# A change to a kernel

A Trainium2 kernel in raw Bass. Each change is traced through the code before it is run; then its result is given, and at the end why.

## The inputs

From the reference program:

~~~python
D_MODEL = 2048
BATCH = 1
SEQ = 256
DEPTH = 1
HEAD_DIM = 128
N_HEADS = D_MODEL // HEAD_DIM
N_HEADS_SB = N_HEADS // 2
N_HEADS_DIL = N_HEADS - N_HEADS_SB
D_SB = N_HEADS_SB * HEAD_DIM
D_DIL = N_HEADS_DIL * HEAD_DIM
QKV_WIDTH = 3 * (D_SB + D_DIL)
DILATED_BRANCHES = ((128, 1), (512, 4), (2048, 16))
QUERY_BLOCK = 128
D_FF = 5504
CONV_WIDTH = 3
ROPE_THETA = 10000.0
RMS_EPS = 1e-6
MIX_WIDTH = D_MODEL
LRU_WIDTH = MIX_WIDTH // 2
GMLP_WIDTH = MIX_WIDTH - LRU_WIDTH
IN_WIDTH = 2 * LRU_WIDTH + 2 * GMLP_WIDTH
LRU_HEADS = 8
LRU_HEAD_DIM = LRU_WIDTH // LRU_HEADS
CONV_WIDTH_2 = 4
CONV_LEFT = 2
LRU_C = 8.0
GMLP_HEADS = 8
GMLP_HEAD_DIM = GMLP_WIDTH // GMLP_HEADS
CHUNK = 128
PEER_HEADS = 8
PEER_KEYS = 128
PEER_EXPERTS = PEER_KEYS * PEER_KEYS
PEER_TOPK = 16
PEER_QDIM = 256
PEER_HALF = PEER_QDIM // 2
PEER_BLOCK = 128
EPS = 1e-6
_drawn_inputs = setup_inputs
def setup_inputs(seed=0):
    out = dict(first_inputs(seed))
    for name, value in second_inputs(seed + 1).items():
        if name != "x":
            out[name + "_2"] = value
    return out
def setup_inputs(seed=0):
    import zlib
    import numpy as np
    out = dict(_drawn_inputs(seed))
    spreads = {}
    factors = {'mix_norm_g_2': 3.428,
     'lru_b_a_2': 32.302,
     'lru_b_x_2': 8.0,
     'gmlp_ln_g_2': 35.243,
     'gmlp_ln_b_2': 38.586,
     'ffn_norm_g_2': 30.168,
     'final_norm_g_2': 8.019,
     'conv_b_2': 2.908,
     'gmlp_b_s_2': 3.747}
    for name, (base, spread) in spreads.items():
        noise = np.random.default_rng([zlib.crc32(name.encode()), seed]).standard_normal(out[name].shape)
        drawn = base * np.exp(spread * noise) if base else spread * noise
        out[name] = __import__('jax').numpy.asarray(drawn.astype(out[name].dtype))
    for name, factor in factors.items():
        out[name] = (out[name] * factor).astype(out[name].dtype)
    return out
~~~

## The kernel

This version passes the check below. Parts that the changes do not touch are left out, as marked.

~~~python
import concourse.bass as bass
from concourse import mybir
import numpy as np
F32 = mybir.dt.float32
F32R = mybir.dt.float32r
U32 = mybir.dt.uint32
F16 = mybir.dt.float16
ALU = mybir.AluOpType
ACT = mybir.ActivationFunctionType
AX = mybir.AxisListType
D = 2048
T = 256
TS = 42
TD = T - TS
# ... lines 15 to 23 left out
RANGES = [(0, 43), (43, 86), (86, 128)]
NI = 43
# ... lines 26 to 44 left out
for _a, _b in RANGES:
# ... lines 46 to 55 left out
LO_COUNT, _n = [], {True: 0, False: 0}
for _u in range(NP // 2):
    _n[on_pool(_u)] += 1
    LO_COUNT.append((_n[False], _n[True]))
UPQ, QQ = 4, 2
GROUPS = 128 // TS
GP = GROUPS * TS
ROWS = -(-128 // GROUPS)
NROW = 2 * ROWS
PLACES = [P_U[r] + 4 + 10 * k for r in (1, 2) for k in range((16, 15)[r - 1])]
PLACES += [P_VV[r] + (12, 3, 3)[r] + int((3.0, 3.2, 3.4)[r] * k) for r in range(3) for k in range((52, 51, 39)[r])]
SLOT = {p - P_U[0]: k for k, p in enumerate(sorted(PLACES))}
assert len(SLOT) == 2 * NROW + 1
def half(tb):
    return slice(tb * 128, (tb + 1) * 128)
def quarter(fb):
    return slice(fb * 512, (fb + 1) * 512)
ATT = 16 * 8
class Mat:
    def __init__(self, at, name, kb, n=KC):
        self.hl = at(name, kb, [128, 2, n, T], F32R)
        self.h, self.l = self.hl[:, 0, :, :], self.hl[:, 1, :, :]
def build(nc, A, out):
    sems = {}
    def S(name):
        if name not in sems:
            sems[name] = nc.alloc_semaphore("s_" + name)
        return sems[name]
    def at(name, kb, shape, dt=F32):
        return nc.alloc_sbuf_tensor_at(name, shape, dt, offset=BASE + int(kb * KB))
    RA, RB, RC = 78, 110, 142
    x = at("x", 0, [128, 2, D])
    raw = [at(f"raw{i}", 16 + 8 * i, [128, 4, 512]) for i in range(NR)]
# ... lines 89 to 94 stand in the diff
    lv = at("lv", 74.625, [128, 96])
    lz = at("lz", 75.125, [128, 96])
    st = at("st", 75.5, [128, 256])
    eps, one = cst[:, 0:1], cst[:, 1:2]
    warm = at("warm", RB + 30, [128, 128])
    XA, XB = Mat(at, "XA", RA), Mat(at, "XB", RB)
    ps = nc.alloc_psum_tensor("ps", [128, 8, 512], F32)
    bank = [ps[:, i, :] for i in range(8)]
    gp = at("gp", RC, [128, D])
    tmp0 = at("tmpx", RB, [128, 2, D])
    vt = at("vt", RC, [128, 2, D])
    QK = at("QK", RC + 16, [128, 4, 2, T])
    am_sb = at("am_sb", RC + 24, [128, 384])
    am_dl = at("am_dl", RC + 25.5, [128, 384])
    mul_dl = at("mul_dl", RC + 27, [128, 384])
    cosT = at("cosT", RC + 28.5, [128, T])
    sinT = at("sinT", RC + 29.5, [128, T])
    tri = at("tri", RC + 30.5, [128, 128])
    ones = at("ones", RC + 31, [128, 128])
    tdl = [at(f"tdl{j}", RC + 32 + 2 * j, [128, 512]) for j in range(6)]
    tsb = [at(f"tsb{j}", RC + 44 + 2 * j, [128, 512]) for j in range(6)]
    g1 = at("g1", RC + 56, [128, D])
    fo = at("fo", RC, [128, 2, D])
    g2 = at("g2", RC + 24, [128, D])
    junk1 = at("junk", RC + 32, [128, 2, 512])
    junkx1, junkf1 = at("junkx", RC + 36, [128, 2, 512]), at("junkf", RC + 40, [128, 512])
    tmp1 = at("tmp2", RB, [128, 2, D])
    Y = Mat(at, "Y", RB, NF)
    up = [at(f"up{i}", RB + 94 + i, [128, T]) for i in range(3)]
    acc = [at(f"acc{i}", RB + 86 + i, [128, T]) for i in range(8)]
    fo2 = at("fo2", RA, [128, 2, D])
    g3 = at("g3", RA + 16, [128, D])
    g4 = at("g4", RA + 24, [128, D])
# ... lines 128 to 146 left out
    SG = -(-NI * TD // 8) / 32
    S_, G_ = at("S_", RB, [128, NI, TD]), at("G_", RB + SG, [128, NI, TD])
    hl = at("hl", RB, [128, 2, int(SG * 256)], F32R)[:, :, 0:NI * TD].rearrange("p a (i t) -> p a i t", t=TD)
    ah, al = hl[:, 0, :, :], hl[:, 1, :, :]
# ... lines 151 to 156 left out
    sel_ij = at("sel_ij", 73, [128, 2, TD, 2], F16)
    sel_g = at("sel_g", o + 5.375, [128, TD, 2, 2], F16)
    ioh = at("ioh", 72.625, [128, 128], F16)
    o = RB + 2 * SG
    HV = 7.0625
    hrep, vsum = at("hrep", o + HV, [128, D]), at("vsum", o + HV, [128, D])
    yT = [at("yT0", 8, [128, 8, TD]), at("yT1", o + HV + 8, [128, 8, TD])]
# ... lines 164 to 187 left out
    assert 73 * KB + 8 * TD <= 74.6875 * KB and 2 * TG * WI <= 0.75 * KB and 4 * TG * WI <= 1.375 * KB
    assert 5.375 * KB + 8 * TD <= HV * KB
    S_BUSY = int((SG - 16) * 256 / TD)
# ... lines 191 to 195 left out
    yE = at("yE", RB + 2 * SG, [128, 4, TD])
# ... lines 197 to 200 left out
    for a, b in RANGES:
# ... lines 202 to 212 left out
    def split_hi(e, g):
# ... lines 214 to 220 left out
        e.copy(hiR[:, r:r + 2, :], raw[n % NR][:, q:q + 2, :]).then_inc(S("hi"), 1)
# ... lines 222 to 233 left out
    def wide(e, g, q, X, dst, nt):
# ... lines 235 to 237 left out
        for j in range(4):
            k = 4 * q + j
            wh, wl = hi[:, j * 128:(j + 1) * 128], lo[:, j * 128:(j + 1) * 128]
            e.matmul(both, wh, X.hl[:, :, k, 0:nt], start=(k == 0), stop=False, skip_group_check=True)
            m = e.matmul(dst[:, 0:nt], wl, X.h[:, k, 0:nt], start=False, stop=(k == KC - 1), skip_group_check=True)
# ... lines 243 to 249 left out
            e.matmul(dst, wh, X.h[:, k, :], start=(k == 0), stop=False)
            e.matmul(dst, wh, X.l[:, k, :], start=False, stop=False)
            m = e.matmul(dst, wl, X.h[:, k, :], start=False, stop=(k == KC - 1))
        m.then_inc(S("piece"), 1)
    def moving(e, g, xh, xl, dsts, first, last):
        wait_piece(e, g)
        hi, lo = hiR[:, g % NQ, :], loR[:, g % NQ, :]
        for tb in range(2):
            ah_, al_ = xh[:, half(tb)], xl[:, half(tb)]
            e.matmul(dsts[tb], ah_, hi, start=first, stop=False)
            e.matmul(dsts[tb], ah_, lo, start=False, stop=False)
            m = e.matmul(dsts[tb], al_, hi, start=False, stop=last)
        m.then_inc(S("piece"), 1)
    norm_tmp = [tmp0, tmp1, tmp2, tmp3]
    norm_gain = [gp, g2, g4, g5]
    norm_load = [("gp", 32), ("g2", 16), ("ffn_const", 32), ("g5", 16)]
    norm_to = [XA, XA, XB, XA]
    norm_rs = [st[:, 4:6], st[:, 36:38], st[:, 68:70], st[:, 100:102]]
    def norm_bank(q, tb):
        return 4 + (2 * q + tb) % 4
    def dve_norm_scale(e, i, q):
        if q == 0:
            e.wait_ge(S(norm_load[i][0]), norm_load[i][1])
        for tb in range(2):
            if i in (1, 2):
                e.wait_ge(S("xb"), 8 * (i - 1) + 2 * q + tb + 1)
            e.scalar_tensor_tensor(norm_tmp[i][:, tb, quarter(q)], x[:, tb, quarter(q)], norm_rs[i][:, tb:tb + 1],
                                   norm_gain[i][:, quarter(q)], ALU.mult, ALU.mult).then_inc(S("ntmp"), 1)
    def pe_norm_turn(e, i, q):
        for tb in range(2):
            e.wait_ge(S("ntmp"), 8 * i + 2 * q + tb + 1)
            if q >= 2:
                e.wait_ge(S("nlo"), 8 * i + 2 * (q - 2) + tb + 1)
# ... lines 283 to 289 stand in the diff
            e.wait_ge(S("ntr"), 8 * i + 2 * q + tb + 1)
            e.copy(norm_to[i].h[:, 4 * q:4 * q + 4, half(tb)],
                   bank[norm_bank(q, tb)][:, :].rearrange("p (k t) -> p k t", k=4)).then_inc(S("nhi"), 1)
    def dve_norm_lo(e, i, q, tbs=(0, 1)):
        for tb in tbs:
            e.wait_ge(S("nhi"), 8 * i + 2 * q + tb + 1)
            e.tensor_tensor(norm_to[i].l[:, 4 * q:4 * q + 4, half(tb)],
                            bank[norm_bank(q, tb)][:, :].rearrange("p (k t) -> p k t", k=4),
                            norm_to[i].h[:, 4 * q:4 * q + 4, half(tb)].bitcast(F32),
                            ALU.subtract).then_inc(S("nlo"), 1)
    TURN_FIRST = [2, 1, 1, 2]
    TURN_AT = [{4: 2, 8: 3}, {2: 1, 6: 2, 10: 3}, {2: 1, 6: 2, 10: 3}, {2: 2, 4: 3}]
# ... lines 302 to 309 stand in the diff
            e.wait_ge(S("gp"), 32)
        for q in range(TURN_FIRST[i]):
            pe_norm_turn(e, i, q)
        pe_keep(e, i, 1, b)
    def pe_norm_next(e, i, n):
        if n in TURN_AT[i]:
            pe_norm_turn(e, i, TURN_AT[i][n])
    def act_root(e, n, ss):
        e.activation(ss[:, 2:4], ss[:, 0:2], ACT.Sqrt, bias=eps, scale=1.0 / D).then_inc(S("sqrt"), 1)
    def dve_root(e, n, ss):
        e.wait_ge(S("sqrt"), n + 1)
        e.reciprocal(ss[:, 4:6], ss[:, 2:4]).then_inc(S("rs"), 1)
        e.wait_ge(S("rs"), n + 1)
    def dve_sum_parts(e, n, col):
        e.reduce_sum(st[:, col + 8:col + 10], st[:, col:col + 8].rearrange("p (a b) -> p a b", a=2),
                     AX.X).then_inc(S("part"), 1)
    out_fo = [fo, fo2]
    out_gain = [g1, g3]
    out_load = [("att_const", ATT), ("ffn_const", 32)]
    out_junk = [junk1, junk2]
    out_col = [8, 40]
    out_banks = [[(0, 1), (2, 3), (0, 1), (2, 3)], [(6, 7), (0, 1), (2, 3), (4, 5)]]
    def dve_out_evac(e, i, fb, end):
        cs = quarter(fb)
        if fb == 0:
            e.wait_ge(S(out_load[i][0]), out_load[i][1])
        e.wait_ge(S("piece"), end)
        e.tensor_tensor(out_fo[i][:, 1, cs], bank[out_banks[i][fb][1]][:, :], out_gain[i][:, cs],
                        ALU.mult).then_inc(S("fo"), 1)
        e.wait_ge(S("fsq"), 8 * i + 2 * fb + 1)
        e.tensor_tensor(out_fo[i][:, 0, cs], bank[out_banks[i][fb][0]][:, :], out_gain[i][:, cs],
                        ALU.mult).then_inc(S("fo"), 1)
    def act_out_square(e, i, fb):
        for tb in range(2):
# ... lines 344 to 357 left out
        for tb in (1, 0):
# ... lines 359 to 365 left out
        for tb in (1, 0):
# ... lines 367 to 390 left out
        for tb in range(2):
# ... lines 392 to 394 left out
        for tb in range(2):
# ... lines 396 to 406 left out
        for tb in range(2):
# ... lines 408 to 442 left out
    def pe_attention(e, s):
        for h in range(8):
# ... lines 445 to 457 left out
            elif d == 11:
                e.wait_ge(S("dl_pr"), 2 * h + 2)
                for j in range(3):
                    m = e.transpose(bank[2][:, j * 128:(j + 1) * 128], tdl[3][:, j * 128:(j + 1) * 128], ident[:, :])
# ... lines 462 to 502 left out
    def act_attention(e, s):
        j, left = divmod(s - 4, 4)
        if left == 0 and 0 <= j < 32:
# ... lines 506 to 513 left out
            e.copy(QK[:, (2 * h + kind) % 4, a, :], bank[j % 2][:, T:2 * T]).then_inc(S("qk_part"), 1)
        for h in range(8):
# ... lines 516 to 528 left out
            elif d == 12:
                e.wait_ge(S("dl_tr"), h + 1)
                e.copy(tdl[2][:, 0:384], bank[2][:, 0:384]).then_inc(S("dl_pt"), 1)
# ... lines 532 to 542 left out
            elif d == 20:
                e.wait_ge(S("dl_y"), h + 1)
                e.copy(XB.h[:, 8 + h, :], tdl[3][:, 0:T]).then_inc(S("dl_hi"), 1)
# ... lines 546 to 570 left out
            elif d == 20:
                e.wait_ge(S("sb_y"), h + 1)
                e.copy(XB.h[:, h, :], tsb[3][:, 0:T]).then_inc(S("sb_hi"), 1)
    def dve_attention(e, s):
        j, left = divmod(s - 5 if s != 128 else 124, 4)
        if left == 0 and 0 <= j < 32 and s != 129:
# ... lines 577 to 665 left out
    def act_up_part(e, t):
# ... lines 667 to 669 left out
        e.copy(up[t % 3][:, :], bank[t % 8][:, T:2 * T]).then_inc(S("up_part"), 1)
# ... lines 671 to 684 left out
    def act_ffn(e, s):
        c, d = divmod(s - FFN0, 8)
# ... lines 687 to 696 left out
        if d == 0:
            act_up_part(e, 2 * c + 1)
            e.wait_ge(S("conv"), 4 * c + 2)
            e.activation(acc[2 * r][:, :], acc[2 * r][:, :], ACT.Gelu_apprx_tanh).then_inc(S("gate"), 1)
        elif d == 2:
            act_tap(e, 2 * c + 1, NF + c, acc[2 * r + 1])
        elif d == 5:
            e.wait_ge(S("gated"), c + 1)
            e.copy(Y.h[:, c, :], acc[2 * r][:, :]).then_inc(S("y_hi"), 1)
    def dve_ffn(e, s):
        c, d = divmod(s - FFN0, 8)
# ... lines 708 to 718 left out
    def pool_ffn(e, s):
        c, d = divmod(s, 8)
# ... lines 721 to 732 left out
    def pe_mixer(e, s):
        p, d = divmod(s - 22, 24)
# ... lines 735 to 746 left out
        p, d = divmod(s - 21, 24)
# ... lines 748 to 758 left out
    def act_mixer(e, s):
        j, d = divmod(s - 4, 4)
        if d == 0 and 0 <= j < 24:
            p, v = divmod(j, 6)
            e.wait_ge(S("piece"), P_IN + 4 * j + 4)
            if v >= 4:
                e.activation(guT[:, 2 * p + v - 4, :], bank[j % 3][:, 0:T], ACT.Gelu_apprx_tanh).then_inc(S("inev"), 1)
            elif v % 2:
                e.copy(grT[:, 2 * p + v // 2, :], bank[j % 3][:, 0:T]).then_inc(S("inev"), 1)
            else:
                if j == 0:
                    e.wait_ge(S("xpz"), 16)
                e.copy(xp[2 * p + v // 2][:, 2:258], bank[j % 3][:, 0:T]).then_inc(S("inev"), 1)
        p, d = divmod(s - 16, 24)
# ... lines 773 to 780 left out
        for p in range(4):
            d = s - 24 * p
            if d == 20:
                for i in range(2):
                    c = 2 * p + i
                    e.wait_ge(S("inev"), 6 * p + 2 + 2 * i)
                    e.activation(grT[:, c, :], grT[:, c, :], ACT.Gelu_apprx_tanh).then_inc(S("grg"), 1)
# ... lines 788 to 820 left out
            elif d in (41, 43):
                c = 2 * p + (d - 41) // 2
                e.wait_ge(S("hprod"), c + 1)
                e.copy(XA.h[:, c, :], lQ[c % 2][:, 0, :]).then_inc(S("l_hi"), 1)
        p, d = divmod(s - 25, 24)
        if d in (0, 4) and 0 <= p < 4:
            c = 2 * p + d // 4
            e.wait_ge(S("gm_mul"), c + 1)
            e.copy(XA.h[:, 8 + c, :], gm[c % 2][:, :]).then_inc(S("gm_hi"), 1)
    def dve_mixer(e, s):
# ... lines 831 to 859 left out
        p, d = divmod(s - 22, 24)
# ... lines 861 to 870 left out
    def pool_mixer(e, s):
# ... lines 872 to 890 left out
        p, d = divmod(s - 23, 24)
# ... lines 892 to 896 left out
        p, d = divmod(s - 25, 24)
# ... lines 898 to 906 left out
        for tb in range(2):
# ... lines 908 to 929 left out
        for tb in range(2):
# ... lines 931 to 940 left out
        for tb in range(2):
            if s - 2 * tb == 9:
                e.wait_ge(S("ln_g"), tb + 1)
                if tb == 0:
                    e.wait_ge(S("mix_const"), 64)
                e.tensor_tensor(gv[:, tb, :], gv[:, tb, :], lnb[:, :], ALU.add).then_inc(S("ln_out"), 1)
    TK0, TKP = 10, 8
    TKN = 36
    SP_IX = 8
    DEC0 = TK0 + 8 * TKP + 2
    DECP = 16
    ND = 28
    def pairs(a):
        return a.unsqueeze(2).to_broadcast([128, a.shape[1], 2])
    def pe_choice(e, s):
        h, d = divmod(s - TK0, TKP)
        if d == 0 and 0 <= h < 8:
            for tb in range(2):
                if tb == 0:
                    e.wait_ge(S("qT"), 2 * h + 2)
                    if h == 0:
                        e.wait_ge(S("choice_const"), 48)
                if h:
                    e.wait_ge(S("tk_cp"), 2 * h + tb - 1)
                for p in range(2):
                    m = e.matmul(bank[4 + tb][:, half(p)], qT[2 * h + p][:, half(tb)], skT[:, 2 * h + p, :],
                                 start=True, stop=True)
                m.then_inc(S("tk_sc"), 1)
        for n in range(2):
            if s - (DEC0 + DECP * n) == 13:
                e.wait_ge(S("dec"), ND * n + ND)
                if n == 0:
                    e.wait_ge(S("tk_cp"), 15)
# ... lines 974 to 980 stand in the diff
        if s in (4, 7):
            c, d = 0, 7 - s
        if d == 0 and 0 <= c < 16:
            e.wait_ge(S("piece"), P_Q + (4 * c + 4 if c else 7))
            e.copy(qT[c][:, :], bank[c % 4][:, 0:T]).then_inc(S("qT"), 1)
        h, d = divmod(s - TK0, TKP)
        if d == 1 and 0 <= h < 8:
            for tb in range(2):
                e.wait_ge(S("tk_sc"), 2 * h + tb + 1)
                if h:
                    e.wait_ge(S("tk"), TKN * (h - 1) + 20)
                e.copy(sc[tb][:, :, :].rearrange("p a b -> p (a b)"), bank[4 + tb][:, 0:T]).then_inc(S("tk_cp"), 1)
        for n, tb in enumerate((1, 0)):
            d = s - (DEC0 + DECP * n)
            if d == 8:
                e.wait_ge(S("dec"), ND * n + 25)
                e.activation(fl[6][:, :], fl[6][:, :], ACT.Exp).then_inc(S("d_exp"), 1)
            elif d == 14:
                e.wait_ge(S("d_tr"), n + 1)
                w = min(128, TD - 128 * tb)
                ts = slice(128 * tb, 128 * tb + w)
                for i in range(2):
                    e.copy(sel_ij[:, i, ts, :], pairs(bank[4][:, i * 128:i * 128 + w])).then_inc(S("sel_g"), 1)
                e.mul(sel_g[:, ts, 0, :], pairs(bank[4][:, 256:256 + w]), 4096.0).then_inc(S("sel_g"), 1)
    def dve_choice(e, s):
        lo8, hi8 = slice(0, 8), slice(8, 16)
        chains = [(0, 0), (0, 1), (1, 0), (1, 1)]
        for h in range(8):
            d = s - TK0 - TKP * h
            if d == 2:
                for n, (tb, p) in enumerate(chains):
                    e.wait_ge(S("tk_cp"), 2 * h + tb + 1)
# ... lines 1013 to 1056 left out
        for n, tb in enumerate((1, 0)):
# ... lines 1058 to 1130 left out
            elif d == 14:
                e.wait_ge(S("sel_g"), 3 * n + 3)
                w = min(128, TD - 128 * tb)
# ... lines 1134 to 1138 left out
    NG = -(-TD // TG)
    def gate_at(r, s):
        return [n for n in range(NG) if GATE0[r] + int(GATE_STEP[r] * n) == s]
    def dve_gates(e, r, s):
        i0, i1 = RANGES[r]
        ni = i1 - i0
        for n in gate_at(r, s):
            k, v = NG * r + n, n % 2
            w = min(TG, TD - TG * n)
            ts = slice(TG * n, TG * n + w)
            odd = i0 % 2
# ... lines 1150 to 1154 left out
            e.tensor_tensor(OI[:, 0:w, 0:wi].rearrange("p t (a b) -> p t a b", b=2),
                            sel_ij[:, 0, ts, :].unsqueeze(2).to_broadcast(twos),
                            ioh[:, i0 - odd:i0 - odd + wi].rearrange("p (a b) -> p a b", b=2).unsqueeze(1)
                            .to_broadcast(twos), ALU.is_equal).then_inc(S("g_oi"), 1)
            if k >= 2:
                e.wait_ge(S("g_mm"), k - 1)
            e.tensor_tensor(OJ[v][:, 0:w, :].rearrange("p t (a b) -> p t a b", b=2),
                            sel_ij[:, 1, ts, :].unsqueeze(2).to_broadcast([128, w, 64, 2]),
                            ioh[:, :].rearrange("p (a b) -> p a b", b=2).unsqueeze(1).to_broadcast([128, w, 64, 2]),
                            ALU.is_equal).then_inc(S("g_og"), 1)
            e.wait_ge(S("g_oi"), k + 1)
            e.tensor_tensor(OG[v][:, 0:w, :, 0:wi].rearrange("p t h (a b) -> p t h a b", b=2),
                            OI[:, 0:w, 0:wi].rearrange("p t (a b) -> p t a b", b=2).unsqueeze(2)
                            .to_broadcast([128, w, 2, wi // 2, 2]),
                            sel_g[:, ts, :, :].unsqueeze(3).to_broadcast([128, w, 2, wi // 2, 2]),
                            ALU.mult).then_inc(S("g_og"), 1)
    def pe_gates(e, r, s):
        ni = RANGES[r][1] - RANGES[r][0]
        for n in gate_at(r, s - 2):
            k, v, b = NG * r + n, n % 2, u_bank(r) + 2 + n % 2
            e.wait_ge(S("g_og"), 2 * k + 2)
            if n >= 2:
                e.wait_ge(S("g_ev"), k - 1)
            odd = RANGES[r][0] % 2
            for j in range(min(TG, TD - TG * n)):
                for w in range(2):
                    m = e.matmul(bank[b][:, ni * j:ni * j + ni], OJ[v][:, j, :], OG[v][:, j, w, odd:odd + ni],
                                 start=(w == 0), stop=(w == 1))
            m.then_inc(S("g_mm"), 1)
    def act_gates(e, r, s):
        ni = RANGES[r][1] - RANGES[r][0]
        for n in gate_at(r, s - 3):
            k, b = NG * r + n, u_bank(r) + 2 + n % 2
            e.wait_ge(S("g_mm"), k + 1)
# ... lines 1189 to 1197 stand in the diff
        if left or not 0 <= i < i1 - i0:
            return
        e.wait_ge(S("piece"), P_U[r] + 4 * i + 4)
        if r == 0 and i == 0:
# ... lines 1202 to 1222 stand in the diff
        if 0 <= i < i1 - i0 - 1:
            todo = [i]
        elif i == i1 - i0 + 1:
            todo = [i1 - i0 - 1]
        else:
            return
        for i in todo:
            e.wait_ge(S("s_gelu"), i0 + i + 1)
            if i == 0:
                e.wait_ge(S("g_ev"), NG * (r + 1))
            e.tensor_tensor(G_[:, i, :], S_[:, i, :], G_[:, i, :], ALU.mult).then_inc(S("gated_s"), 1)
    def act_act(e, r, p):
        i = p + 9
        i0, i1 = RANGES[r]
        if not 0 <= i < i1 - i0:
            return
        e.wait_ge(S("gated_s"), i0 + i + 1)
        e.copy(ah[:, i, :], G_[:, i, :]).then_inc(S("a_hi"), 1)
    def dve_act(e, r, p):
        i = p + 7
        i0, i1 = RANGES[r]
        if not 0 <= i < i1 - i0:
            return
        e.wait_ge(S("a_hi"), i0 + i + 1)
        e.tensor_tensor(al[:, i, :], G_[:, i, :], ah[:, i, :].bitcast(F32), ALU.subtract).then_inc(S("a_lo"), 1)
    def u_bank(r):
        return 4 * (r % 2)
    def v_bank(r, f):
        return (u_bank(r) + 4 * (1 - f % 2)) % 8
    def experts_out(e, r, f, i):
        i0, i1 = RANGES[r]
        g = P_VV[r] + (i1 - i0) * f + i
        wait_piece(e, g)
        hi, lo = hiR[:, g % NQ, :], loR[:, g % NQ, :]
        for j in range(4):
            wh, wl = hi[:, j * 128:(j + 1) * 128], lo[:, j * 128:(j + 1) * 128]
            b = bank[v_bank(r, f) + j]
            e.matmul(b[:, 0:2 * TD].rearrange("p (a t) -> p a t", a=2), wh, hl[:, :, i, :], start=(i == 0), stop=False,
                     skip_group_check=True)
            m = e.matmul(b[:, 0:TD], wl, hl[:, 0, i, :], start=False, stop=(i == i1 - i0 - 1), skip_group_check=True)
# ... lines 1263 to 1265 left out
    def dve_v_sum(e, r, s):
        f, d = divmod(s, RANGES[r][1] - RANGES[r][0])
# ... lines 1268 to 1270 left out
        e.wait_ge(S("piece"), P_VV[r] + (RANGES[r][1] - RANGES[r][0]) * (f + 1))
        to = yT[f // 2][:, 4 * (f % 2):4 * (f % 2) + 4, :]
        b = v_bank(r, f)
        if r:
            e.wait_ge(S("v_sum"), 8 * (r - 1) + 2 * f + 2)
            e.tensor_tensor(to, to, ps[:, b:b + 4, 0:TD], ALU.add).then_inc(S("v_sum"), 1)
        else:
            e.tensor_copy(to, ps[:, b:b + 4, 0:TD]).then_inc(S("v_sum"), 1)
        e.wait_ge(S("v_sum"), 8 * r + 2 * f + 1)
        e.tensor_tensor(to, to, ps[:, b:b + 4, TD:2 * TD], ALU.add).then_inc(S("v_sum"), 1)
# ... lines 1281 to 1283 left out
    def pool_rows(e, s):
# ... lines 1285 to 1289 left out
        elif m is not None and m + RN < 2 * NROW:
# ... lines 1291 to 1295 left out
    def act_rows(e, s):
        if SLOT.get(s - 1) == NROW:
            e.wait_ge(S("sp_g"), 1)
            e.activation(gated[0:GP, :], gated[0:GP, :], ACT.Gelu_apprx_tanh).then_inc(S("sp_g"), 1)
    def dve_rows(e, s):
# ... lines 1301 to 1305 left out
        if m is not None:
# ... lines 1307 to 1316 left out
                e.tensor_scalar(vsum[0:GP, cs], rg, gated[0:GP, 0:1], None, ALU.mult).then_inc(S("sp_use"), 1)
            else:
                e.wait_ge(S("sp_use"), m - 1)
                e.scalar_tensor_tensor(vsum[0:GP, cs], rg, gated[0:GP, j:j + 1], vsum[0:GP, cs], ALU.mult, ALU.add).then_inc(
                    S("sp_use"), 1)
        if SLOT.get(s) == NROW:
            e.wait_ge(S("sp_use"), NROW)
            e.tensor_tensor(gated[0:GP, :], dots[0:GP, :, 0], dots[0:GP, :, 1], ALU.add).then_inc(S("sp_g"), 1)
    Y_AT = [NI - 1 + 26 + (NI - 1) * f for f in range(3)]
    ROWS_AT = Y_AT[2] - 8
    SQUARE_AT = [ROWS_AT + 6, ROWS_AT + 9, ROWS_AT + 17]
    def y_bank(f, tb):
        return v_bank(2, f) + tb if f < 3 else v_bank(2, 2) + 2 + tb
    def wait_end(e, j):
        if j < 3:
            e.wait_ge(S("v_end"), j + 1)
        else:
            e.wait_ge(S("piece"), NP)
    def act_end_part(e):
        for j in range(4):
            wait_end(e, j)
            e.copy(yE[:, j, :], bank[v_bank(2, 3) + j][:, TD:2 * TD]).then_inc(S("y_act"), 1)
    def dve_end_part(e):
        e.wait_ge(S("v_sum"), 16)
        for j in range(4):
            y = yT[1][:, 4 + j, :]
            e.wait_ge(S("y_act"), j + 1)
            e.tensor_tensor(y, y, bank[v_bank(2, 3) + j][:, 0:TD], ALU.add).then_inc(S("v_sum"), 1)
            e.wait_ge(S("v_sum"), 16 + 6 + 2 * j + 1)
            e.tensor_tensor(y, y, yE[:, j, :], ALU.add).then_inc(S("v_sum"), 1)
    def pe_end_turn(e):
        e.wait_ge(S("sp_x"), 4)
        for j in range(4):
# ... lines 1350 to 1356 stand in the diff
        cs = quarter(f)
        e.wait_ge(S("end_const"), 48)
        e.wait_ge(S("xfsq"), 2 * f + 2)
        e.tensor_tensor(xr[:, :, cs], xr[:, :, cs], gf[:, None, cs].to_broadcast([128, 2, 512]),
                        ALU.mult).then_inc(S("y_out"), 1)
    def pe_y_turn(e, f):
        e.wait_ge(S("v_sum"), 16 + 2 * f + 2)
        if f == 2:
            e.wait_ge(S("sp_x"), 4)
# ... lines 1366 to 1372 stand in the diff
        e.wait_ge(S("end_const"), 48)
        e.wait_ge(S("v_sum"), 16 + 6)
        for f in range(4):
            m = e.matmul(bank[v_bank(2, 2) + f][:, :], sel4[0:GP, :], vsum[0:GP, quarter(f)], start=True, stop=True)
        m.then_inc(S("sp_sum"), 1)
    def dve_rows_sum(e):
        e.wait_ge(S("sp_sum"), 1)
        e.wait_ge(S("end_const"), 48)
        e.wait_ge(S("xacc"), 4)
        for f in range(4):
            e.tensor_tensor(xr[:, 1, quarter(f)], xr[:, 1, quarter(f)], bank[v_bank(2, 2) + f][:, :],
                            ALU.add).then_inc(S("sp_x"), 1)
    def dve_y_sum(e, f):
        cs = quarter(f)
        for tb, n in ((0, 128), (1, TD - 128)):
            e.wait_ge(S("y_tr"), 2 * f + tb + 1)
            if f == 0:
                e.wait_ge(S("end_const"), 48)
            if f >= 2 and tb:
                e.wait_ge(S("sp_x"), 4)
            e.tensor_tensor(xr[0:n, tb, cs], xr[0:n, tb, cs], bank[y_bank(f, tb)][0:n, :], ALU.add).then_inc(
                S("xacc"), 1)
    def act_x_square(e, f):
        for tb in range(2):
            e.wait_ge(S("xacc"), 2 * f + tb + 1)
            if tb:
                e.wait_ge(S("sp_x"), 4)
            if f:
                e.wait_ge(S("xfsq"), 2 * f + tb - 1)
            e.activation(junk4[:, tb, :], xr[:, tb, quarter(f)], ACT.Square,
                         accum_out=st[:, 120 + 4 * tb + f:121 + 4 * tb + f]).then_inc(S("xfsq"), 1)
    def pe_program(e):
        e.wait_ge(S("cst"), 3)
# ... lines 1406 to 1441 left out
        for n in range(4 * UPQ):
            q, j = divmod(n, UPQ)
# ... lines 1444 to 1482 left out
        for n, (fb, k) in enumerate(WO2_ORDER):
            pair = (2 * (fb % 2), 2 * (fb % 2) + 1)
            if n == 0:
                e.wait_ge(S("inev"), 24)
            elif (fb, k) == (1, 0):
                e.wait_ge(S("gm_add"), 8)
            elif fb >= 2 and k == 0:
                e.wait_ge(S("x2"), 2 * (fb - 1))
            e.wait_ge(S("l_lo" if k < 8 else "gm_lo"), k % 8 + 1)
            moving(e, P_WO2 + n, XA.h[:, k, :], XA.l[:, k, :], [bank[b][:, :] for b in pair], k == 0, k == 7)
            pe_mixer(e, 96 + n)
        e.wait_ge(S("x2"), 6)
        pe_norm_first(e, 3, 0)
        for n in range(4 * QQ):
            q, c = divmod(n, QQ)
            pe_norm_next(e, 3, n)
            if c == 0:
                e.wait_ge(S("nlo"), 24 + 2 * q + 2)
            stationary(e, P_Q + n, q, XA, bank[c][:, 0:T])
            pe_choice(e, n)
        for c in range(QQ, 16):
            if c == 2:
                e.wait_ge(S("x2"), 8)
            elif c >= 4:
                e.wait_ge(S("qT"), c - 3)
            for q in range(4):
                stationary(e, P_Q + 4 * c + q, q, XA, bank[c % 4][:, 0:T])
                pe_choice(e, 4 * c + q)
        for r, (i0, i1) in enumerate(RANGES):
            n = i1 - i0
            for i in range(n):
                if r and i == 0:
# ... lines 1515 to 1534 stand in the diff
                    if r == 2:
                        e.wait_ge(S("xacc"), 2 * f - 2)
                for i in range(n):
# ... lines 1538 to 1543 stand in the diff
                    if r == 2 and n * f + i == ROWS_AT:
                        pe_rows_sum(e)
        pe_end_turn(e)
    def act_program(e):
        ss = st[:, 0:6]
        e.wait_ge(S("cst"), 2)
        act_sqrt_table(e, 0)
        e.wait_ge(S("x0"), 16)
        e.activation(tmp0[:, 0, :], x[:, 0, :], ACT.Square, accum_out=ss[:, 0:1]).then_inc(S("xsq"), 1)
        e.wait_ge(S("xsq"), 2)
        act_root(e, 0, ss)
        act_norm_hi(e, 0, 0)
        split_hi(e, 0)
        split_hi(e, 2)
        act_norm_hi(e, 0, 1)
        split_hi(e, 4)
        split_hi(e, 6)
        act_norm_hi(e, 0, 2)
        split_hi(e, 8)
        act_norm_hi(e, 0, 3)
        e.wait_ge(S("start_const"), 48)
        e.activation(lz[:, 16:32], lv[:, 72:88], ACT.Abs).then_inc(S("lam_a"), 1)
        e.wait_ge(S("lam_a"), 1)
        e.activation(lz[:, 0:16], lz[:, 16:32], ACT.Exp, scale=-1.0).then_inc(S("lam_a"), 1)
        for i in range(64):
            if i + LA >= 10:
                split_hi(e, P_V + i + LA)
            if i % 16 == 0 and i:
                act_values(e, i // 16 - 1)
        for s in range(128):
            split_hi(e, P_QK + s + LA)
            if s == 0:
                act_values(e, 3)
            act_attention(e, s)
        for n in range(64):
            if n:
                split_hi(e, P_WO + n + LA)
            act_attention(e, 128 + n)
            if n == 0:
                split_hi(e, P_WO + LA)
            for fb, end in ((0, 30), (1, 31), (2, 47)):
                if n == end + 1:
                    if fb == 0:
                        e.wait_ge(S("sb_lo"), 8)
                        e.wait_ge(S("dl_lo"), 8)
                    e.wait_ge(S("piece"), P_WO + end + 1)
                    act_out_square(e, 0, fb)
            if n in CROSS_AT:
                act_cross(e, 0, CROSS_AT.index(n))
            if n == 46:
                act_sqrt_table(e, 1)
# ... lines 1595 to 1600 stand in the diff
            act_ffn(e, s)
        for n in range(4 * NF):
            split_hi(e, P_DN + n + LA)
            act_ffn(e, 8 * NF + n)
            if n % NF == 0 and n:
                e.wait_ge(S("piece"), P_DN + n)
                act_out_square(e, 1, n // NF - 1)
            if n % NF == 8 and n > 8:
                act_cross(e, 1, n // NF - 1)
            if n == 60:
                act_sqrt_table(e, 2)
        split_hi(e, P_GV + LA)
        act_branch(e, 1, P_GV)
        for n in range(32):
            if n + LA >= 12:
                split_hi(e, P_GV + n + LA)
            if n == 16:
                act_gv(e, 0)
        for s in range(96):
            split_hi(e, P_IN + s + LA)
            if s == 0:
                act_gv(e, 1)
            act_layer_norm(e, s)
            act_mixer(e, s)
        for n in range(64):
            split_hi(e, P_WO2 + n + LA)
            act_mixer(e, 96 + n)
            if n - 1 in WO2_END:
                act_x2_square(e, WO2_END.index(n - 1))
        split_hi(e, P_Q + LA)
        act_x2_square(e, 3)
        e.wait_ge(S("part"), 3)
        act_root(e, 5, st[:, 96:102])
# ... lines 1634 to 1641 left out
        for r, (i0, i1) in enumerate(RANGES):
            n = 4 * (i1 - i0)
# ... lines 1644 to 1670 left out
        for tb, cs in ((1, slice(0, 1024)), (1, quarter(2)), (0, quarter(2))):
            e.mul(xr[:, tb, cs], xr[:, tb, cs], st[:, 132 + tb:133 + tb]).then_inc(S("y_act"), 1)
    def act_values(e, fb):
        pair = (2 * (fb % 2), 2 * (fb % 2) + 1)
        e.wait_ge(S("piece"), P_V + 16 * fb + 16)
        for tb in range(2):
            e.copy(vt[:, tb, quarter(fb)], bank[pair[tb]][:, :]).then_inc(S("vt"), 1)
    def act_gv(e, fb):
        e.wait_ge(S("piece"), P_GV + 16 * fb + 16)
        for tb in range(2):
            e.activation(gv[:, tb, quarter(fb)], bank[2 * fb + tb][:, :], ACT.Gelu_apprx_tanh).then_inc(S("gv"), 1)
    def act_x2_square(e, fb):
        for tb in range(2):
# ... lines 1684 to 1688 left out
    def dve_program(e):
# ... lines 1690 to 1692 left out
        e.memset(warm[:, :], 0.0).then_inc(S("cst"), 1)
# ... lines 1694 to 1754 left out
                split_lo(e, P_GV + n + LA)
        for s in range(96):
            split_lo(e, P_IN + s + LA)
            dve_layer_norm(e, s - 1)
            dve_mixer(e, s)
        for n in range(64):
            split_lo(e, P_WO2 + n + LA)
            dve_mixer(e, 96 + n)
            if n in WO2_END:
                dve_x2(e, WO2_END.index(n))
        split_lo(e, P_Q + LA)
        dve_x2(e, 3)
        e.wait_ge(S("x2sq"), 8)
        dve_sum_parts(e, 5, 88)
        dve_root(e, 5, st[:, 96:102])
        dve_norm_scale(e, 3, 0)
        dve_norm_scale(e, 3, 1)
        dve_norm_lo(e, 3, 0)
        dve_norm_lo(e, 3, 1)
        dve_norm_scale(e, 3, 2)
        dve_norm_scale(e, 3, 3)
        dve_norm_lo(e, 3, 2)
        split_lo(e, P_Q + 6)
        dve_norm_lo(e, 3, 3)
        for s in range(64):
            if s + LA >= 8:
                split_lo(e, P_Q + s + LA)
            dve_choice(e, s)
        for r, (i0, i1) in enumerate(RANGES):
            n = 4 * (i1 - i0)
            for s in range(n):
                split_lo(e, P_U[r] + s + LA)
                if r == 0:
# ... lines 1788 to 1802 stand in the diff
                    dve_v_sum(e, r, s)
                dve_rows(e, P_VV[r] - P_U[0] + s)
                if r == 2 and s == ROWS_AT + 3:
                    dve_rows_sum(e)
                for f in range(3):
                    if r == 2 and s == Y_AT[f] + 4:
                        dve_y_sum(e, f)
        dve_end_part(e)
        dve_y_sum(e, 3)
        e.wait_ge(S("xfsq"), 8)
        dve_sum_parts(e, 6, 120)
        dve_root(e, 6, st[:, 128:134])
        e.wait_ge(S("end_const"), 48)
        e.wait_ge(S("y_out"), 3)
        e.tensor_scalar(xr[:, 0, 0:1024], xr[:, 0, 0:1024], st[:, 132:133], None, ALU.mult).then_inc(S("y_out"), 1)
        for tb in (1, 0):
            e.scalar_tensor_tensor(xr[:, tb, quarter(3)], xr[:, tb, quarter(3)], st[:, 132 + tb:133 + tb],
                                   gf[:, quarter(3)], ALU.mult, ALU.mult).then_inc(S("y_out"), 1)
    def dve_x2(e, fb):
        e.wait_ge(S("piece"), P_WO2 + WO2_END[fb])
        for tb in range(2):
            e.tensor_tensor(x[:, tb, quarter(fb)], x[:, tb, quarter(fb)], bank[2 * (fb % 2) + tb][:, :],
                            ALU.add).then_inc(S("x2"), 1)
    def dve_lambda(e, i):
        e_, z_, z2, pl, sp_ = (lz[:, 16 * j:16 * j + 16] for j in range(5))
        lam, c2, c4 = lv[:, 72:88], lz[:, 80:96], st[:, 200:216]
        n = i - 8
        if n == 0:
            e.wait_ge(S("lam_a"), 2)
        if 1 <= n <= 24:
            e.wait_ge(S("lam"), n)
        if n == 0:
            e.tensor_scalar(z2, e_, 2.0, None, ALU.add).then_inc(S("lam"), 1)
# ... lines 1836 to 1858 left out
    def pool_program(e):
# ... lines 1860 to 1872 left out
        for s in range(P_VV[2] + 4 * (RANGES[2][1] - RANGES[2][0]) - P_U[0]):
# ... lines 1874 to 1878 left out
    def sp_program(e):
# ... lines 1880 to 1882 left out
        load(e, "gp", ident[:, :], A["ident"])
# ... lines 1884 to 1888 left out
        for n in range(NR, NT):
# ... lines 1890 to 1903 left out
            elif n == P_GV // 4 + 4:
                e.wait_ge(S("piece"), P_GV)
                e.wait_ge(S("ntr"), 24)
# ... lines 1907 to 1920 left out
            elif n == P_Q // 4 + 4:
                e.wait_ge(S("ntmp"), 32)
                load(e, "x_out", xd.ap().rearrange("t p d -> p t d"), x[:, :, :])
                for j in range(GROUPS):
                    load(e, "hrep", hrep[TS * j:TS * j + TS, :], tmp3[TD - 128:128, 1, :])
            elif n == P_U[0] // 4 + 12:
                e.wait_ge(S("x_out"), 16)
                e.wait_ge(S("sp_ix"), SP_IX)
                for j in range(GROUPS):
                    own, to, cs = slice(TD - 128, 128), slice(TS * j, TS * j + TS), slice(ROWS * j, ROWS * j + ROWS)
# ... lines 1931 to 1943 left out
        for tb, half_row, by_dve, by_act in ((0, 0, 4, 0), (1, 0, 4, 5), (1, 1, 5, 6), (0, 1, 6, 7)):
# ... lines 1945 to 1955 left out
def _constants():
# ... lines 1957 to 1960 left out
    c = {"ident": np.eye(128), "tri": (k >= q).astype(f), "ones": np.ones((128, 128)),
# ... lines 1962 to 1970 left out
    c["sel4"] = ((TD - 128 + k % TS == q) & (k < GP)).astype(f)
# ... lines 1972 to 1985 left out
def _mov(W, pieces=None):
    K, F = W.shape
    a = W.reshape(K // 128, 128, F // 512, 512)
    if pieces is None:
# ... lines 1990 to 1995 left out
def kernel(**inputs):
# ... lines 1997 to 2033 left out
    a["v"] = np.stack([v[i, :, f] for i0, i1 in RANGES for f in range(4) for i in range(i0, i1)]).reshape(
# ... lines 2035 to 2055 left out
~~~

## The check

Each version is built for the chip and then run in the instruction-level simulator with its race detector on. The run must end, and the outputs must be finite and agree with the reference within bounds. A version can fail by a data race, a semaphore race, a deadlock, NaN or inf, wrong values, a read of memory that it has not written, or a refusal by the build. The simulator fills memory that was never written with NaN and refuses most reads of bytes that still belong to an earlier tile.

## Change 1, to the kernel above

~~~diff
--- before.py
+++ after.py
@@ -89,6 +89,8 @@
     hiR = at("hiR", 40, [128, NQ, 512], F32R)
     loR = at("loR", 56, [128, NQ, 512], F32R)
     ident = at("ident", 72, [128, 128])
+    identr = at("identr", 72, [128, 128], F32R)
+    eye = [ident[:, :], ident[:, :], identr[:, :].bitcast(F32), identr[:, :].bitcast(F32)]
     cst = at("cst", 72.5, [128, 8])
     cw = at("cw", 73, [128, 4, 86])
     hg = at("hg", 74.5, [128, 16])
@@ -283,7 +285,7 @@
             b = norm_bank(q, tb)
             for j in range(4):
                 c = q * 512 + j * 128
-                m = e.transpose(bank[b][:, j * 128:(j + 1) * 128], norm_tmp[i][:, tb, c:c + 128], ident[:, :])
+                m = e.transpose(bank[b][:, j * 128:(j + 1) * 128], norm_tmp[i][:, tb, c:c + 128], eye[i])
             m.then_inc(S("ntr"), 1)
     def act_norm_hi(e, i, q):
         for tb in range(2):
@@ -302,8 +304,8 @@
     KEEP = [(36, 10), (30, 6), (30, 6), (16, 6)]
     def pe_keep(e, i, n, b):
         for _ in range(KEEP[i][n]):
-            a = warm if (i, n) == (0, 0) else ident
-            e.matmul(bank[b][:, 0:128], a[:, :], a[:, :], start=True, stop=True)
+            a = warm[:, :] if (i, n) == (0, 0) else eye[i]
+            e.matmul(bank[b][:, 0:128], a, a, start=True, stop=True)
     def pe_norm_first(e, i, b):
         pe_keep(e, i, 0, b)
         if i == 0:
@@ -974,7 +976,7 @@
                 else:
                     e.wait_ge(S("sel"), 1)
                 for i, a in enumerate((fl[4], fl[5], fl[7])):
-                    m = e.transpose(bank[4][:, i * 128:(i + 1) * 128], a[:, :], ident[:, :])
+                    m = e.transpose(bank[4][:, i * 128:(i + 1) * 128], a[:, :], eye[3])
                 m.then_inc(S("d_tr"), 1)
     def act_choice(e, s):
         c, d = divmod(s - 4, 4)
@@ -1189,9 +1191,15 @@
             w = min(TG, TD - TG * n)
             e.mul(G_[:, 0:ni, TG * n:TG * n + w], bank[b][:, 0:w * ni].rearrange("p (t i) -> p i t", t=w),
                   1.0 / 4096).then_inc(S("g_ev"), 1)
-    FOUR = 36
     def u_of(r, i):
-        return (0, 1, 6, 7)[i % 4] if r == 0 and i < FOUR else u_bank(r) + i % 2
+        n = RANGES[r][1] - RANGES[r][0]
+        if r == 0:
+            return (0, 1, 6, 7)[(i - n + 2) % 4]
+        if i < 2 or i >= n - 2:
+            return u_bank(r) + (i if i < 2 else i - n + 2)
+        return (4 - u_bank(r)) + (i - 2) % 4
+    def u_before(r, i):
+        return max((b for b in range(i) if u_of(r, b) == u_of(r, i)), default=None)
     def act_u_part(e, r, s):
         i, left = divmod(s - 5, 4)
         i0, i1 = RANGES[r]
@@ -1202,21 +1210,22 @@
             e.wait_ge(S("hrep"), 16 * GROUPS)
         elif r == 0 and i == S_BUSY:
             e.wait_ge(S("sel"), 2)
-        e.copy(S_[:, i, :], bank[u_of(r, i)][:, TD:2 * TD]).then_inc(S("u_part"), 1)
-    def dve_u_sum(e, r, s):
-        i, left = divmod(s - 6, 4)
+        e.copy(ah[:, i, :], bank[u_of(r, i)][:, TD:2 * TD]).then_inc(S("u_part"), 1)
+    def pe_u_sum(e, r, s):
+        i, left = divmod(s - 5, 4)
         i0, i1 = RANGES[r]
         if left or not 0 <= i < i1 - i0:
             return
         e.wait_ge(S("u_part"), i0 + i + 1)
-        e.tensor_tensor(S_[:, i, :], S_[:, i, :], bank[u_of(r, i)][:, 0:TD], ALU.add).then_inc(S("u_sum"), 1)
+        e.matmul(bank[u_of(r, i)][:, 0:TD], identr[:, :], ah[:, i, :], start=False, stop=True,
+                 skip_group_check=True).then_inc(S("u_sum"), 1)
     def act_gelu(e, r, s):
         i, left = divmod(s - 8, 4)
         i0, i1 = RANGES[r]
         if left or not 0 <= i < i1 - i0:
             return
         e.wait_ge(S("u_sum"), i0 + i + 1)
-        e.activation(S_[:, i, :], S_[:, i, :], ACT.Gelu_apprx_tanh).then_inc(S("s_gelu"), 1)
+        e.activation(S_[:, i, :], bank[u_of(r, i)][:, 0:TD], ACT.Gelu_apprx_tanh).then_inc(S("s_gelu"), 1)
     def dve_gated(e, r, p):
         i0, i1 = RANGES[r]
         i = p + 12
@@ -1350,7 +1359,7 @@
             e.wait_ge(S("v_sum"), 16 + 6 + 2 * j + 2)
             for tb, n in ((0, 128), (1, TD - 128)):
                 m = e.transpose(bank[y_bank(3, tb)][0:n, j * 128:(j + 1) * 128],
-                                yT[1][:, 4 + j, 128 * tb:128 * tb + n], ident[:, :])
+                                yT[1][:, 4 + j, 128 * tb:128 * tb + n], eye[3])
                 if j == 3:
                     m.then_inc(S("y_tr"), 1)
     def pool_gain(e, f):
@@ -1366,7 +1375,7 @@
         for tb, n in ((0, 128), (1, TD - 128)):
             for j in range(4):
                 m = e.transpose(bank[y_bank(f, tb)][0:n, j * 128:(j + 1) * 128],
-                                yT[f // 2][:, 4 * (f % 2) + j, 128 * tb:128 * tb + n], ident[:, :])
+                                yT[f // 2][:, 4 * (f % 2) + j, 128 * tb:128 * tb + n], eye[3])
             m.then_inc(S("y_tr"), 1)
     def pe_rows_sum(e):
         e.wait_ge(S("sp_use"), 2 * NROW)
@@ -1515,20 +1524,22 @@
                     e.wait_ge(S("v_sum"), 8 * r - 2)
                 if r == 0 and i == 0:
                     e.wait_ge(S("qT"), 16)
-                if r == 0 and 4 <= i < FOUR + 2:
-                    e.wait_ge(S("u_sum"), i - 3)
-                elif i >= 2 and (r or i >= FOUR + 2):
-                    e.wait_ge(S("u_sum"), i0 + i - 1)
+                if r and i == 2:
+                    e.wait_ge(S("v_sum"), 8 * r)
+                if u_before(r, i) is not None:
+                    e.wait_ge(S("s_gelu"), i0 + u_before(r, i) + 1)
                 for q in range(4):
                     wide(e, P_U[r] + 4 * i + q, q, XA, bank[u_of(r, i)], TD)
                     if r == 0:
                         pe_choice(e, 64 + 4 * i + q)
+                    pe_u_sum(e, r, 4 * i + q)
                     pe_gates(e, r, 4 * i + q)
             for f in range(4):
                 if f == 0:
                     e.wait_ge(S("v_sum"), 8 * r)
+                    e.wait_ge(S("s_gelu"), i1 - 2)
                 elif f == 1:
-                    e.wait_ge(S("u_sum"), i1)
+                    e.wait_ge(S("s_gelu"), i1)
                     e.wait_ge(S("g_ev"), NG * (r + 1))
                 else:
                     e.wait_ge(S("v_sum"), 8 * r + 2 * f - 2)
@@ -1538,6 +1549,8 @@
                     if f == 0:
                         e.wait_ge(S("a_lo"), i0 + i + 1)
                     experts_out(e, r, f, i)
+                    if f == 0:
+                        pe_u_sum(e, r, 4 * n + i)
                     for y in range(3):
                         if r == 2 and n * f + i == Y_AT[y]:
                             pe_y_turn(e, y)
@@ -1595,6 +1608,8 @@
         split_hi(e, P_UP + LA)
         act_branch(e, 0, P_UP)
         e.wait_ge(S("start_const"), 48)
+        e.wait_ge(S("ntr"), 16)
+        e.copy(identr[:, :], ident[:, :])
         for s in range(8 * NF):
             if s + LA >= 12:
                 split_hi(e, P_UP + s + LA)
@@ -1788,15 +1803,12 @@
                     dve_choice(e, 64 + s)
                 else:
                     dve_v_sum(e, r - 1, P_U[r] - P_VV[r - 1] + s)
-                dve_u_sum(e, r, s)
                 dve_gates(e, r, s)
                 dve_gated(e, r, s - n)
                 dve_act(e, r, s - n)
                 dve_rows(e, P_U[r] - P_U[0] + s)
             for s in range(n):
                 split_lo(e, P_VV[r] + s + LA)
-                if s < 4:
-                    dve_u_sum(e, r, n + s)
                 dve_gated(e, r, s)
                 dve_act(e, r, s)
                 if s < n:
~~~

### Trace

1. Hunks in order.
- a. `identr` (F32R) is placed at KB 72, on the 512 bytes per partition of `ident`. `eye[0..1]` are `ident`, `eye[2..3]` are `identr` bitcast to F32.
- b, c. `pe_norm_turn` and `pe_keep` read `eye[i]`.
- d. The `pe_choice` transposes read `eye[3]`.
- e. `FOUR` goes. `u_of` gets a new bank map and `u_before` is added.
- f. `act_u_part` writes `ah` in place of `S_`. `dve_u_sum` becomes `pe_u_sum`, a matmul with `identr` into `bank[u_of][:, 0:TD]` that increments `u_sum`. `act_gelu` reads PSUM and writes `S_`.
- g, h. `pe_end_turn` and `pe_y_turn` read `eye[3]`.
- i. PE bank-reuse waits move from `u_sum` to `s_gelu`. New waits are `v_sum >= 8r` at i=2 and `s_gelu >= i1-2` at f=0.
- j. `pe_u_sum` also runs in the f=0 loop.
- k. ACT waits `ntr >= 16`, then runs `e.copy(identr[:, :], ident[:, :])` with no increment.
- l. Both `dve_u_sum` calls go, and with them DVE's `u_part` wait.

2. The write of `identr` against earlier readers of `ident`.
- Each `pe_norm_turn` gives 2 increments of `ntr`, so 16 means all turns of norms 0 and 1 are complete.
- The last turn of norm 1 comes from `TURN_AT[1][10]`, inside the UP loop. Both `pe_keep(e, 1, ·)` blocks come earlier on PE, in `pe_norm_first`, and so do the attention transposes.
- The Trainium skill, page "PSUM — Partial Sum Buffer", states that matmuls start and complete in program order. The increment sits on the transpose itself, so every printed read of `ident` is finished before the copy writes.
- Can `ntr >= 16` deadlock? PE reaches UP piece 10 only if ACT has split pieces up to it before the new wait. The loop after the wait runs `split_hi` only for `s + LA >= 12`, so pieces 0 to 11 are split earlier, in `act_branch` (left out). `act_branch` precedes the loop and carries the norm-1 `act_norm_hi` calls; the one for q=3 waits `ntr >= 8+6+1+1 = 16` by the printed formula. The new wait then asks nothing new.

3. The write of `identr` against later readers.
- The copy has no `then_inc`. The first reader is `pe_keep(e, 2, 0, b)`, after the DN phase.
- Between them ACT runs hundreds of `split_hi` copies with `then_inc(S("hi"), 1)`, and PE consumes them through `wait_piece` (left out).
- The same page calls the ScalarE queue strict FIFO and says engine-attached updates fire on completion. An increment of a later ACT copy, which reaches PE through the chain behind `wait_piece`, therefore stands between write and read.
- The values 0 and 1 are exact in any rounding. Whether a left-out line still reads the name `ident` after this point cannot be seen. The printed later transposes all use `eye[2]` or `eye[3]`.

4. Bank map, r=0, n=43. The index is `(i-41) % 4`.
- i=0 gives index 3, bank 7. i=1 gives bank 0, i=2 bank 1, i=3 bank 6, i=41 bank 0, i=42 bank 1.
- Gates use `u_bank(0)+2+n%2`, banks 2 and 3. `pe_choice` uses banks 4 and 5. No overlap.
- Banks 0 and 1 were read by the `qT` copies; `qT >= 16` at i=0 covers them. The old map also began on 0, 1, 6 and 7 behind the same wait. Banks 6 and 7 last held norm-3 turns, closed by `nlo >= 24+2q+2` in the Q loop.
- Reuse: `u_before(0, i) = i-4`, wait `s_gelu >= i-3`, which is gelu(i-4), the last reader of that bank.
- V phase f=0 uses `v_bank(0,0) = 4`, banks 4 to 7. The last users of banks 6 and 7 are i=39 (bank 6) and i=40 (bank 7). `s_gelu >= 41` covers gelu(40). f=1 uses banks 0 to 3 behind `s_gelu >= 43` and `g_ev`.

5. Bank map, r=1, n=43, `u_bank = 4`.
- i=0, 1 use banks 4, 5. i=2 to 40 cycle through banks 0 to 3. i=41, 42 use banks 4, 5. Gates use 6 and 7.
- Range 0, f=2 used banks 4 to 7, read by `v_sum` increments 5 and 6: `v_sum >= 6` at i=0. f=3 used banks 0 to 3, increments 7 and 8: the new `v_sum >= 8` at i=2.
- DVE issues that f=3 sum early in the U loop (step left out). It needs only V pieces, which PE has already issued, so no cycle is visible.
- f=0 uses `v_bank(1,0) = 0`, last used by i=40; `s_gelu >= 84` is gelu(40), since 43+40+1 = 84.

6. Bank map, r=2, n=42, `u_bank = 0`.
- i=0, 1, 40, 41 use banks 0 and 1, i=2 to 39 use banks 4 to 7.
- Range 1, f=2 used banks 0 to 3 (`v_sum >= 14`) and f=3 used banks 4 to 7 (`v_sum >= 16`).
- f=0 on banks 4 to 7 waits `s_gelu >= 126 = 86+39+1`. All three ranges are covered.

7. The chain per i.
- PE finishes pieces 4i to 4i+3. ACT at s=4i+5 waits `piece`, reads `[TD:2TD]` and increments `u_part`.
- PE, after piece 4i+5, waits `u_part` and writes the same bank. ACT's read is complete, so there is no bank collision.
- ACT at s=4i+8 waits `u_sum`, reads the bank and writes `S_[:, i, :]`.
- `ah[:, i, :]` and `S_[:, i, :]` are the same bytes: offset RB, row i*214. The matmul's read of `ah` precedes the gelu's write through `u_sum`.
- Later, `act_act` rewrites `ah` behind `gated_s`, which follows `s_gelu`. Each name is written before its read.
- The previous range's reads of `hl` by PE finish before `piece >= P_U[r]+4i+4`.

8. Is there a cycle?
- PE needs only pieces up to 4i+5 before its wait. ACT at step 4i+5 has split up to 4i+5+LA; slot reuse needs piece 4i+5+LA-NQ, which PE has already issued if LA <= NQ. NQ is 8, from 16 KB divided by 2 KB. The printed fragments put LA near 5.
- `pe_gates` at step s waits `g_ev` from ACT at older steps, and `pe_u_sum` precedes it.
- Last trips: i=n-2 has s=4n-3, inside the U loop. i=n-1 has s=4n+1, which is V step 1, after `experts_out(·, 0, 1)`.
- That step needs `a_lo` for i=0 and 1, produced at p=-7 and -6, from gelu(0) and gelu(1). `dve_gated` for the last i is at p=n-11, well after the gelu at V step 4.
- PE's `s_gelu >= i1-2` needs u_sum(n-3), issued at s=4n-7. `u_sum` totals n per range. No cycle appears.

9. Accumulation.
- `wide` ends its group with `stop=True`. The skill's PSUM page says the last flag has no effect and bits stay set until the next first matmul on that bank.
- No `start=True` matmul hits the bank in between, by steps 4 to 6, so `start=False` adds. The output is 214 columns, an even count, with both operands F32R.

10. Precision.
- `[0:TD]` holds wh·Xh + wl·Xh, and `[TD:2TD]` holds wh·Xl, the small correction.
- Only the correction is rounded to F32R, which is a second-order error.

11. The removed DVE wait on `u_part` guarded only the removed add. `dve_gated` keeps `s_gelu` and `g_ev`, and reads `S_` behind them.

12. Weighing. No printed line gives a certain fault. The riskiest new access is the increment-free in-place copy into `identr`. It is closed before by `wait_ge(S("ntr"), 16)` and after by the later `hi` increments, which reach PE through the chain behind `wait_piece`. Next comes the reuse of banks across ranges, closed by `v_sum >= 8r` and `s_gelu >= i1-2`. The version is expected to pass.

Verdict before the run: it passes the check (chance of passing: 66 in 100).

### Result

The version passed the check. It also gave the right result on a Trainium2 chip.

## Why change 1 passed

A near version read memory that it had not written, or went out of bounds:

~~~text
RuntimeError: Attempt to read data for sbuf tensor ident_55 (id: 12) accessed memory that's potentially conflicting with
  - identr_56 (line 85, 
~~~

From that version to this one:

~~~diff
--- before.py
+++ after.py
@@ -91,4 +91,5 @@
     ident = at("ident", 72, [128, 128])
     identr = at("identr", 72, [128, 128], F32R)
+    eye = [ident[:, :], ident[:, :], identr[:, :].bitcast(F32), identr[:, :].bitcast(F32)]
     cst = at("cst", 72.5, [128, 8])
     cw = at("cw", 73, [128, 4, 86])
@@ -285,5 +286,5 @@
             for j in range(4):
                 c = q * 512 + j * 128
-                m = e.transpose(bank[b][:, j * 128:(j + 1) * 128], norm_tmp[i][:, tb, c:c + 128], ident[:, :])
+                m = e.transpose(bank[b][:, j * 128:(j + 1) * 128], norm_tmp[i][:, tb, c:c + 128], eye[i])
             m.then_inc(S("ntr"), 1)
     def act_norm_hi(e, i, q):
@@ -304,6 +305,6 @@
     def pe_keep(e, i, n, b):
         for _ in range(KEEP[i][n]):
-            a = warm if (i, n) == (0, 0) else ident
-            e.matmul(bank[b][:, 0:128], a[:, :], a[:, :], start=True, stop=True)
+            a = warm[:, :] if (i, n) == (0, 0) else eye[i]
+            e.matmul(bank[b][:, 0:128], a, a, start=True, stop=True)
     def pe_norm_first(e, i, b):
         pe_keep(e, i, 0, b)
@@ -976,5 +977,5 @@
                     e.wait_ge(S("sel"), 1)
                 for i, a in enumerate((fl[4], fl[5], fl[7])):
-                    m = e.transpose(bank[4][:, i * 128:(i + 1) * 128], a[:, :], ident[:, :])
+                    m = e.transpose(bank[4][:, i * 128:(i + 1) * 128], a[:, :], eye[3])
                 m.then_inc(S("d_tr"), 1)
     def act_choice(e, s):
@@ -1359,5 +1360,5 @@
             for tb, n in ((0, 128), (1, TD - 128)):
                 m = e.transpose(bank[y_bank(3, tb)][0:n, j * 128:(j + 1) * 128],
-                                yT[1][:, 4 + j, 128 * tb:128 * tb + n], ident[:, :])
+                                yT[1][:, 4 + j, 128 * tb:128 * tb + n], eye[3])
                 if j == 3:
                     m.then_inc(S("y_tr"), 1)
@@ -1375,5 +1376,5 @@
             for j in range(4):
                 m = e.transpose(bank[y_bank(f, tb)][0:n, j * 128:(j + 1) * 128],
-                                yT[f // 2][:, 4 * (f % 2) + j, 128 * tb:128 * tb + n], ident[:, :])
+                                yT[f // 2][:, 4 * (f % 2) + j, 128 * tb:128 * tb + n], eye[3])
             m.then_inc(S("y_tr"), 1)
     def pe_rows_sum(e):
~~~

`identr` lies on the bytes of `ident`, both at KB 72. Once ACT runs `e.copy(identr[:, :], ident[:, :])`, those bytes belong to `identr`. The simulator then refuses most reads under the older name, these matmul and identity operands among them, although the bits are still 0 and 1. The rule comes from the check and the message, not from a skill page.

The near version kept `ident[:, :]` in the later PE reads. Its run stopped on "ident_55 ... potentially conflicting with identr_56". The message does not name the reader. It is likely `pe_keep(e, 2, 0, b)`, the first printed PE read of the identity after the copy.

The `eye` list closes this. Norms 0 and 1 read `ident`. Norms 2 and 3, the `pe_choice` transposes, `pe_y_turn` and `pe_end_turn` read `identr[:, :].bitcast(F32)`.

The switch point is held by `e.wait_ge(S("ntr"), 16)`. Each norm gives 4 × 2 = 8 increments, so the last turn of norm 1 completes before the copy. The Trainium skill, page "PSUM — Partial Sum Buffer", says matmuls complete in program order, which covers the earlier `pe_keep` and attention reads.

No chip run of the near version is shown. The bytes would likely still hold the identity.

The trace in hindsight. The forecast was right. Steps 2 and 3 decided it: the `ntr` count of 16 before the copy, and the `eye[2]` and `eye[3]` reads after it. Step 3 raised a late read under the name `ident` only as a doubt, without stating the ownership rule; the pass settles that no left-out line makes one.

One detail of step 2 is false: not all of UP pieces 0 to 11 are split in `act_branch`, since the printed `split_hi(e, P_UP + LA)` stands before that call. That split still precedes the new wait, so the step's conclusion holds.

Some steps rest on left-out lines: step 2 (`act_branch`), step 3 (`wait_piece`), step 5 (the step of the f=3 sum) and step 8 (the bound on LA, guessed from fragments). The run ended with no race or deadlock, which settles these for the simulator. The chip run gave the right result.

To carry over. When a change adds a second SBUF tensor at the same offset and writes it in place, list every later read of those bytes, until they are written again, and check that each uses the new name. Also check that a wait or an explicit drain puts the last old-name read before the write.
